# A change to a kernel

A Trainium2 kernel in Tile for eight cores. Each change is traced through the code before it is run; then its result is given, and at the end why.

## The inputs

From the reference program:

~~~python
D_MODEL = 1024
BATCH = 1
SEQ = 256
DEPTH = 2
HEAD_DIM = 64
N_HEADS_DIFF = 8
N_HEADS_MOBA = 8
DIFF_HALF = HEAD_DIM // 2
MOBA_BLOCK = 256
MOBA_TOPK = 3
MOBA_Q_CHUNK = 64
ATTN_Q_BLOCK = 128
GMLP_CHUNK = 128
GMLP_GROUPS = 8
GMLP_WIDTH = 512
CONV_CH = 512
CONV_KERNEL = 31
D_FF = -(-8 * D_MODEL // (3 * 256)) * 256
ROPE_THETA = 10000.0
EPS = 1e-6
N_EVEN = (DEPTH + 1) // 2
N_ODD = DEPTH // 2
EVEN_IN = 3 * N_HEADS_DIFF * HEAD_DIM + 3 * N_HEADS_MOBA * HEAD_DIM
EVEN_OUT = (N_HEADS_DIFF + N_HEADS_MOBA) * HEAD_DIM
ODD_IN = 2 * GMLP_WIDTH + 2 * CONV_CH
ODD_OUT = GMLP_WIDTH + CONV_CH
kernel_name = "hybrid_diffattn_moba_gmlp_conformer_block"
_first_inputs = setup_float32
_narrow_inputs = setup_float32
~~~

The reference program's inputs, by name, type and shape, before any split over the cores:

~~~text
x: bfloat16 [1, 256, 1024]
attn_norm_g: bfloat16 [2, 1024]
ffn_norm_g: bfloat16 [2, 1024]
ffn_w_in: bfloat16 [2, 1024, 5632]
ffn_w_out: bfloat16 [2, 2816, 1024]
even_w_in: bfloat16 [1, 1024, 3072]
even_w_out: bfloat16 [1, 1024, 1024]
diff_q_norm_g: bfloat16 [1, 32]
diff_k_norm_g: bfloat16 [1, 32]
diff_lambda_q1: bfloat16 [1, 32]
diff_lambda_k1: bfloat16 [1, 32]
diff_lambda_q2: bfloat16 [1, 32]
diff_lambda_k2: bfloat16 [1, 32]
diff_subln_g: bfloat16 [1, 64]
moba_q_norm_g: bfloat16 [1, 64]
moba_k_norm_g: bfloat16 [1, 64]
odd_w_in: bfloat16 [1, 1024, 2048]
odd_b_in: bfloat16 [1, 2048]
odd_w_out: bfloat16 [1, 1024, 1024]
gmlp_ln_g: bfloat16 [1, 512]
gmlp_ln_b: bfloat16 [1, 512]
gmlp_w_s: bfloat16 [1, 8, 128, 128]
gmlp_b_s: bfloat16 [1, 8, 128]
conv_w: bfloat16 [1, 31, 512]
conv_b: bfloat16 [1, 512]
conv_ln_g: bfloat16 [1, 512]
conv_ln_b: bfloat16 [1, 512]
~~~

## The kernel

This version passes the check below. Parts that the changes do not touch are left out, as marked.

~~~python
import math
import numpy as np
import ml_dtypes
import concourse.bass as bass
from concourse import mybir
BF = mybir.dt.bfloat16
F16 = mybir.dt.float16
F32 = mybir.dt.float32
AF = mybir.ActivationFunctionType
ALU = mybir.AluOpType
AX = mybir.AxisListType
G8 = [list(range(8))]
EPS = 1e-6
# ... lines 14 to 16 left out
    A = ("core_a", "core_b", "hbm")
# ... lines 18 to 27 left out
        "conv_ln_g": (None, A),
        "conv_ln_b": (None, A),
    }
def _rope(dim):
    inv = 1.0 / (10000.0 ** (np.arange(0, dim, 2, dtype=np.float32) / np.float32(dim)))
    ang = np.arange(256, dtype=np.float32)[:, None] * inv[None, :].astype(np.float32)
    return np.cos(ang).astype(np.float32), np.sin(ang).astype(np.float32)
# ... lines 35 to 42 stand in the diff
    ET = mybir.EngineType
    with tc.sbuf_pool(name="sb", bufs=1) as sb, tc.psum_pool(name="ps", bufs=1) as ps:
        cnt = [0]
        def T(shape, dt, name):
            cnt[0] += 1
            return sb.tile(shape, dt, name=f"{name}_{cnt[0]}")
        def B(h, bank, dt=F32):
            cnt[0] += 1
            n = 512 if dt == F32 else 1024
            return ps.tile([128, n], dt, name=f"p{bank}{h}_{cnt[0]}", tag=f"{bank}{h}", bufs=1)
        last = {}
        def MM(out, lhsT, rhs, start, stop):
            last["pe"] = PE.matmul(out, lhsT, rhs, start=start, stop=stop)
        def TR(out, in_, ident):
            last["pe"] = PE.transpose(out, in_, ident)
        x_in = ins["x"][0]
        xr = [T([128, 1024], BF, f"xr{h}") for h in range(2)]
# ... lines 60 to 67 stand in the diff
        mneg, mnegT = mneg2[:, 128:256], mnegT2[:, 128:256]
        lamv = T([128, 4, 32], BF, "lamv")
        xres = T([128, 2, 128], BF, "xres")
        wo = [T([128, 8, 128], BF, f"wo{l}") for l in range(2)]
        sg = T([64, 1], BF, "sg")
        gown = T([128, 3], BF, "gown")
        fi = [T([128, 8, 2, 352], BF, f"fi{l}") for l in range(2)]
# ... lines 75 to 81 left out
        idn = np.eye(128, dtype=np.float32)
        c16 = np.zeros((128, 704), np.float32)
        msk = np.where(np.arange(128)[None, :] <= np.arange(128)[:, None], 0.0, NEG)
        c16[:, 128:256] = msk
        c16[:, 384:512] = msk.T
        c16[:, 512:640] = np.triu(np.ones((128, 128)))
        c16[:, 640:704] = np.tile(np.eye(64), (2, 1))
# ... lines 89 to 94 stand in the diff
            if depth and len(thr) >= depth:
                tc.add_manual_dep(i.ins, thr[-depth].ins.name, SYNC, reason="bounded loads in flight")
            if gate is not None:
                tc.add_manual_dep(i.ins, gate.ins.name, SYNC, reason="load placed beside arithmetic")
            thr.append(i)
        def load_start():
            A.dma_start(out=xr[0][:], in_=x_in[0:128, :])
            pid = SP.partition_id()
# ... lines 103 to 123 stand in the diff
        def load_xres(pid):
            load(xres[:], x_in.rearrange("(h p) c -> p h c", p=128)[:, :, bass.ds(pid * 128, 128)])
        def load_sg():
            load(sg[:], ins["diff_subln_g"][0].rearrange("(p o) -> p o", o=1))
        def load_wo(l, nm, **kw):
            for j in range(2):
                load(wo[l][64 * j:64 * j + 64], ins[nm][0, 512 * j:512 * j + 512].rearrange("(r p) c -> p r c", p=64), **kw)
        def load_gown(pid, **kw):
            load(gown[:, 0:2], ins["ffn_norm_g"].rearrange("l p -> p l")[bass.ds(pid * 128, 128), :], **kw)
            load(gown[:, 2:3], ins["attn_norm_g"][1].rearrange("(p o) -> p o", o=1)[bass.ds(pid * 128, 128), :], **kw)
        def load_fi(l, gu, k0, n, pid, **kw):
            src = ins["ffn_w_in"][l].rearrange("(k p) c -> p k c", p=128)
            load(fi[l][:, k0:k0 + n, gu, :], src[:, k0:k0 + n, bass.ds(pid * 352 + 2816 * gu, 352)], **kw)
        def load_fo(l, j, **kw):
            n = (128, 128, 96)[j]
            load(fo[l][0:n, j, :], ins["ffn_w_out"][l, 128 * j:128 * j + n, :], **kw)
        def load_ow(j, pid, **kw):
# ... lines 141 to 146 stand in the diff
            load(bsv[:], ins["gmlp_b_s"][0, 0].rearrange("(p o) -> p o", o=1))
            load(ob[:], ins["odd_b_in"].rearrange("o (g c) -> o g c", g=4)[0:1, :, bass.ds(pid * 64, 64)].partition_broadcast(128))
            for j, nm in enumerate(("gmlp_ln_g", "gmlp_ln_b", "conv_ln_g", "conv_ln_b", "conv_b")):
                load(lnp[:, j, :], ins[nm][0:1, :].partition_broadcast(128))
        epsc = T([128, 1], F32, "eps")
        epsr = T([128, 1], F32, "epsr")
        eps2 = T([128, 2], F32, "eps2")
        nhalf = T([128, 2], F32, "nhalf")
        ones = T([128, 128], BF, "ones")
        wz = T([128, 512], BF, "wz")
# ... lines 157 to 168 stand in the diff
        def setup0():
            for m in (1.0, 4.0):
                V.memset(eps8[m][:], m * EPS / 8)
            V.memset(wz[:], 0.0)
            V.memset(epsc[:], EPS)
            V.memset(epsr[:], EPS ** 0.5)
            V.memset(eps2[:, 0:1], 4 * EPS)
            V.memset(eps2[:, 1:2], EPS)
            V.memset(nhalf[:], -0.5)
# ... lines 178 to 212 stand in the diff
            ls = T([128, 2], F32, "ls")
            PL.tensor_mul(lt[:], lamv[:, 0:4:2, :], lamv[:, 1:4:2, :])
            for j in range(2):
                A.activation(lj[:, j, :], lt[:, j, :], AF.Copy, accum_out=ls[:, j:j + 1])
            le = st[0]["le"] = T([128, 2], F32, "le")
            A.activation(le[:], ls[:], AF.Exp)
        def lam_setup2():
            le = st[0]["le"]
            PL.tensor_sub(nlam[:], le[:, 1:2], le[:, 0:1])
            PL.tensor_scalar_add(nlam[:], nlam[:], -(0.8 - 0.6 * math.exp(0.0)))
        sgc = T([128, 1], F32, "sgc")
        def small_setup():
            PL.memset(sgc[64:128], 1.0)
            PL.tensor_scalar_mul(sgc[0:64], sg[:], 1.0 - (0.8 - 0.6 * math.exp(0.0)))
            PL.tensor_copy(gownf[:], gown[:])
            PL.tensor_copy(cf[:], idb)
        def warm(h, bank, n, cols=512):
            w = B(h, bank)
            for _ in range(n):
                MM(w[:, 0:cols], wz[:, 0:128], wz[:, 0:cols], True, True)
        class Half:
            def __init__(self, rc, n):
                self.rc, self.n = rc, n
            def __getitem__(self, _):
                return self.rc[:, self.n]
        class Cols:
            def __init__(self, al, n):
                self.al, self.n = al, n
            def __getitem__(self, _):
                return self.al[:, :, self.n, :]
        box = {}
        for h in range(2):
            for nm in ("ao", "hxa", "rc0", "hxb", "do", "hxc", "rc1", "al"):
                if nm == "rc1":
                    rc = T([128, 2, 8, 64], BF, f"{nm}{h}")
                    for n in range(2):
                        box[f"{nm}{h}{n}"] = Half(rc, n)
                elif nm == "al":
                    al = T([128, 8, 2, 64], BF, f"{nm}{h}")
                    for n in range(2):
                        box[f"{nm}{h}{n}"] = Cols(al, n)
                else:
                    box[f"{nm}{h}"] = T([128, 8, 128], BF, f"{nm}{h}")
            for nm in ("ssa", "ssb", "ssc"):
                box[f"{nm}{h}"] = T([128, 8, 1], F32, f"{nm}{h}")
# ... lines 258 to 266 left out
        AGP = "R p f -> S p R f"
        st = [{}, {}]
        def transpose_x(h):
            s = st[h]
            s["hT"] = T([128, 8, 128], F16, f"hT{h}")
            s["pa"], s["pb"] = B(h, "a", BF), B(h, "b", BF)
            for k in range(8):
                TR((s["pa"], s["pb"])[k // 4][:, 128 * (k % 4):128 * (k % 4) + 128], xr[h][:, 128 * k:128 * k + 128], idb)
        def evac_x(h, j):
            s = st[h]
            p = (s["pa"], s["pb"])[j][:, 0:512].rearrange("p (k s) -> p k s", k=4)
            V.tensor_mul(s["hT"][:, 4 * j:4 * j + 4, :], p, gaf[:, 4 * j:4 * j + 4].unsqueeze(2).to_broadcast([128, 4, 128]))
        def xstat(h):
            s = st[h]
            junk = T([128, 1024], BF, "junk")
            ss = T([128, 2], F32, "ss")
            A.activation(junk[:], xr[h][:], AF.Square, accum_out=ss[:, 0:1])
# ... lines 284 to 298 stand in the diff
            for k in range(8):
                MM(pv[:, 0:128], s["hT"][:, k, :], wi[:, k, 4:6, :], k == 0, k == 7)
# ... lines 301 to 387 stand in the diff
                MM(s["S"][0][:, 0:512], idb, bm(mneg2, 2), True, False)
                MM(s["S"][1][:, 0:256], idb, mneg2, True, False)
# ... lines 390 to 414 stand in the diff
            s["dg"] = T([128, 3, 128], BF, "dg")
            if h == 0:
                V.tensor_reduce(nm[:], s["S"][0][:, 0:384].rearrange("p (m k) -> p m k", m=3), axis=AX.X, op=ALU.max, negate=True)
            else:
                V.tensor_reduce(nm[:, 0:2], s["S"][0][:].rearrange("p (m k) -> p m k", m=2), axis=AX.X, op=ALU.max, negate=True)
        def smax2(h):
            s = st[h]
            nm, dg = s["nm"], s["dg"]
            if h == 0:
                A.activation(dg[:, 2, :], idb, AF.Copy, scale=nm[:, 2:3])
                for m in range(2):
                    V.tensor_scalar_mul(dg[:, m, :], idb, nm[:, m:m + 1])
            else:
                A.activation(dg[:, 1, :], idb, AF.Copy, scale=nm[:, 1:2])
                V.tensor_scalar_mul(dg[:, 0, :], idb, nm[:, 0:1])
                V.tensor_reduce(nm[:, 2:3], s["S"][1][:, 0:256], axis=AX.X, op=ALU.max, negate=True)
                V.tensor_scalar_mul(dg[:, 2, :], idb, nm[:, 2:3])
        def expo(h):
            s = st[h]
            if h == 0:
                s["P"] = T([128, 3, 128], BF, "P0")
                MM(s["E"][0][:, 0:384], ones[:], s["dg"][:].rearrange("p m q -> p (m q)"), False, True)
                A.activation(s["P"][:].rearrange("p m q -> p (m q)"), s["E"][0][:, 0:384], AF.Exp)
            else:
                s["P"] = [T([128, 2, 2, 128], BF, "P1"), T([128, 2, 128], BF, "P2")]
                for b in range(2):
                    MM(s["E"][0][:, 256 * b:256 * b + 256], ones[:], s["dg"][:, 0:2, :].rearrange("p m q -> p (m q)"), False, b == 1)
                for b in range(2):
                    MM(s["E"][1][:, 128 * b:128 * b + 128], ones[:], s["dg"][:, 2, :], False, b == 1)
                A.activation(s["P"][0][:].rearrange("p b m q -> p (b m q)"), s["E"][0][:], AF.Exp)
# ... lines 445 to 451 stand in the diff
                        w = s["P"][:, m, :]
                    else:
                        w = s["P"][0][:, b, m, :] if m < 2 else s["P"][1][:, b, :]
                    MM(po[:, 65 * m:65 * m + 65], w, vt[b][:, m // 2, :], b == 0, b == h)
        def post_a(h):
            s = st[h]
            po = s["po"][:, 0:195].rearrange("p (m d) -> p m d", m=3)
            l1, l2, l3 = (po[:, m, 64:65] for m in range(3))
# ... lines 460 to 467 left out
            s["l"] = (po, l2, l3, ll, rl, zj)
            V.tensor_mul(c[:], l1, nlam[:])
            V.tensor_scalar_mul(ll[:], epsr[:], l1)
            V.tensor_scalar_mul(a1[:], po[:, 0, 0:64], l2)
            V.tensor_scalar(out=ll[:], in0=ll[:], scalar1=l2, scalar2=None, op0=ALU.mult)
            V.scalar_tensor_tensor(out=z[:], in0=po[:, 1, 0:64], scalar=c[:], in1=a1[:], op0=ALU.mult, op1=ALU.add)
        def post_a2(h):
            s = st[h]
            po, l2, l3, ll, rl, zj = s["l"]
            z, es = s["z"], s["es"]
            V.tensor_mul(es[:, 3:4], ll[:], ll[:])
            V.scalar_tensor_tensor(out=zj[:], in0=z[:], scalar=1.0, in1=z[:], op0=ALU.mult, op1=ALU.mult, accum_out=es[:, 0:1])
            V.reciprocal(rl[:], l3)
            A.activation(es[:, 1:2], es[:, 0:1], AF.Ln, scale=1.0 / 64, bias=es[:, 3:4])
            A.activation(es[:, 2:3], es[:, 1:2], AF.Exp, scale=-0.5)
            A.activation(s["o"][:, 64:128], po[:, 2, 0:64], AF.Copy, scale=rl[:])
        def post_b(h):
# ... lines 485 to 487 left out
        def send_o(h, bank):
            s = st[h]
            pt = B(h, bank, BF)
            TR(pt[:, 0:128], s["o"][:], idb)
            s["poT"] = pt
        def send_o2(h, stream):
# ... lines 494 to 496 left out
            if stream == "ao" and h:
                V.tensor_scalar_mul(oT[:], pt[:, 0:128], sgc[:])
            elif stream == "ao":
                A.activation(oT[:], pt[:, 0:128], AF.Copy, scale=sgc[:])
            else:
                V.tensor_copy(oT[:], pt[:, 0:128])
            s["ao"] = gather(f"{stream}{h}", oT[:], AGP)
        def publish_a(h, key, gcol):
# ... lines 505 to 509 left out
        def publish_s(h, key):
# ... lines 511 to 513 left out
            A.activation(s["sqx"][:], px[:, 0:128], AF.Square)
        def publish_x(h, key):
# ... lines 516 to 518 left out
            A.activation(s["xT"][:], px[:, 0:128], AF.Copy)
        def publish_b(h, key):
            s = st[h]
            pss = B(h, "b")
            MM(pss[:, 0:1], s["sqx"][:], ones[:, 0:1], True, True)
            sv = T([128, 1], F32, "sv")
            V.tensor_copy(sv[:], pss[:, 0:1])
            s["ssx"] = gather(f"ss{key}{h}", sv[:], AGP)
        def publish_add(h, key, gcol):
# ... lines 528 to 535 left out
            A.activation(s["sqx"][:], s["xT"][:], AF.Square)
        def rnorm(h, mul):
# ... lines 538 to 540 left out
            V.scalar_tensor_tensor(out=vj[:], in0=s["ssx"][:].rearrange("p r o -> p (r o)"), scalar=mul / 1024,
                                   in1=eps8[mul][:], op0=ALU.mult, op1=ALU.add, accum_out=v[:])
            s["r"] = T([128, 1], F32, "rr")
            PL.tensor_tensor(out=s["r"][:], in0=v[:], in1=nhalf[:, 0:1], op=ALU.pow)
        def out_proj(h, l, res=True):
            s = st[h]
            px = s["px"] = B(h, "a")
            if l == 0:
                MM(px[:, 0:128], xres[:, h, :], idb, True, False)
            elif res:
                MM(px[:, 0:128], cf[:], s["xT"][:], True, False)
            for r in range(8):
                MM(px[:, 0:128], wo[l][:, r, :], s["ao"][:, r, :], not res and r == 0, r == 7)
        FC = ((0, 128), (128, 128), (256, 96))
        def ffn_g(h, l, j):
            s = st[h]
            if j == 0:
                s["pg"] = [B(h, b) for b in ("abc", "cba")[h]]
                s["t1"] = [T([128, n], BF, "t1") for _, n in FC]
            c0, n = FC[j]
            for k in range(8):
                MM(s["pg"][j][:, 0:n], s["hx"][:, k, :], fi[l][:, k, 0, c0:c0 + n], k == 0, k == 7)
        def ffn_r(h):
            s = st[h]
            s["dr"] = T([128, 128], BF, "dr")
            V.tensor_scalar(out=s["dr"][:], in0=idb, scalar1=s["r"][:], scalar2=s["r"][:], op0=ALU.mult, op1=ALU.mult)
        def ffn_gl(h, j):
# ... lines 568 to 570 left out
            A.activation(th[:], s["pg"][j][:, 0:n], AF.Tanh, scale=s["r"][:])
            V.scalar_tensor_tensor(out=s["t1"][j][:], in0=th[:], scalar=1.0, in1=s["pg"][j][:, 0:n], op0=ALU.add, op1=ALU.mult)
        def ffn_t(h, p):
            s = st[h]
            if p == 0:
                s["pt"] = [B(h, "ac"[h]), B(h, "b")]
                for j in range(2):
                    MM(s["pt"][0][:, 128 * j:128 * j + 128], s["t1"][j][:], s["dr"][:], True, True)
            else:
                MM(s["pt"][1][0:96, 0:128], s["t1"][2][:], s["dr"][:], True, True)
        def ffn_t2(h, p):
            s = st[h]
            if p == 0:
                s["tT"] = [T([128, 256], F32, "tT"), T([128, 128], F32, "tTb")]
                A.activation(s["tT"][0][:], s["pt"][0][:, 0:256], AF.Copy)
            else:
                A.activation(s["tT"][1][0:96], s["pt"][1][0:96, 0:128], AF.Copy)
# ... lines 588 to 619 left out
                V.tensor_copy(y, s["py"][0][:])
# ... lines 621 to 665 left out
        def odd_setup_dw():
            cwt = st[0]["cwt"]
            PL.tensor_mul(dw[:], i2.unsqueeze(1).to_broadcast([128, 16, 64]), cwt[:].unsqueeze(2).to_broadcast([128, 16, 64]))
        def odd_setup_b():
            pr = B(1, "d")
            MM(pr[:, 0:1], wmT[:], ones[:, 0:1], True, True)
            rs = T([128, 1], F32, "rsm")
            V.tensor_scalar_mul(rs[:], pr[:, 0:1], 0.5)
            bsf = T([128, 1], F32, "bsf")
            V.tensor_scalar_mul(bsf[:], bsv[:], 0.5)
            V.tensor_scalar(out=Bt[:], in0=lnp[:, 1, :], scalar1=rs[:], scalar2=bsf[:], op0=ALU.mult, op1=ALU.add)
        def odd_setup_c():
            PL.tensor_scalar_mul(g0h[:], lnp[:, 0, :], 0.5)
            PL.tensor_scalar_mul(lnh[:], lnp[:, 2:4, :], 0.5)
            PL.tensor_scalar_mul(cb2[:], lnp[:, 4, :], 2.0)
        def odd_proj(h, k0=0, k1=8):
            s = st[h]
            if k0 == 0:
                s["pp"] = B(h, "a")
            pp = s["pp"]
            for k in range(k0, k1):
                MM(pp[:, 0:256], s["hx"][:, k, :], ow[:, k, :, :], k == 0, k == 7)
        def odd_p(h):
            s = st[h]
            pp, r = s["pp"], s["r"]
            p = s["p"] = [T([128, 128], F32, "podd") for _ in range(2)]
            obf = ob[:].rearrange("p g c -> p (g c)")
            V.scalar_tensor_tensor(out=p[1][:], in0=pp[:, 128:256], scalar=r[:], in1=obf[:, 128:256], op0=ALU.mult, op1=ALU.add)
            t2 = T([128, 64], F32, "t2")
            A.activation(t2[:], p[1][:, 64:128], AF.Tanh, scale=0.5)
            s["t2"] = t2
        def odd_pb(h):
            s = st[h]
            obf = ob[:].rearrange("p g c -> p (g c)")
            V.scalar_tensor_tensor(out=s["p"][0][:], in0=s["pp"][:, 0:128], scalar=s["r"][:], in1=obf[:, 0:128], op0=ALU.mult, op1=ALU.add)
        def odd_p2(h):
# ... lines 702 to 704 left out
            V.scalar_tensor_tensor(out=c2[:], in0=t2[:].unsqueeze(1).to_broadcast([128, 2, 64]), scalar=1.0,
                                   in1=p[1][:, 0:64].unsqueeze(1).to_broadcast([128, 2, 64]), op0=ALU.add, op1=ALU.mult)
        def odd_p3(h):
# ... lines 708 to 710 left out
            A.activation(ga_[:], p[0][:], AF.Square, scale=math.sqrt(0.044715))
            s["ga"] = ga_
        def odd_p4(h):
# ... lines 714 to 716 left out
            V.scalar_tensor_tensor(out=gb_[:], in0=ga_[:], scalar=1.0, in1=p[0][:], op0=ALU.add, op1=ALU.mult)
            s["gb"] = gb_
        def odd_gt(h):
            s = st[h]
            s["gt"] = T([128, 128], F32, "get")
            A.activation(s["gt"][:], s["gb"][:], AF.Tanh, scale=math.sqrt(2.0 / math.pi))
        def odd_ct(h):
            s = st[h]
            pl, pu = B(h, "b", BF), B(h, "c", BF)
            TR(pl[:, 0:128], s["c2"][:].rearrange("p a b -> p (a b)"), idb)
            TR(pu[:, 0:128], s["c2"][:].rearrange("p a b -> p (a b)"), idb)
            t0 = 128 * h
            V.tensor_copy(cbuf[0:64, 30 + t0:158 + t0], pl[0:64, 0:128])
            A.activation(cbuf[64:128, 14 + t0:142 + t0], pu[64:128, 0:128], AF.Copy)
        def odd_gel(h):
# ... lines 732 to 734 left out
            V.scalar_tensor_tensor(out=gl[:], in0=s["gt"][:], scalar=1.0, in1=s["p"][0][:], op0=ALU.add, op1=ALU.mult)
# ... lines 736 to 739 left out
            PL.tensor_mul(s["uG"][:], gl[:, 0:64], g0h[:])
            PL.tensor_mul(s["uB"][:], gl[:, 0:64], Bt[:])
        def odd_conv(h):
            s = st[h]
            t0 = 128 * h
            pc = s["pc"] = B(h, "d")
            for k in range(16):
                MM(pc[:, 0:64], cbuf[:, t0 + k:t0 + k + 128], dw[:, k, :], k == 0, k == 15)
        def odd_cv(h):
# ... lines 749 to 752 left out
            s["rb"] = gather(f"bs{h}", s["bs"][:], "R p g f -> S p g R f")
        def odd_stat(h):
            s = st[h]
            s["mv"] = T([128, 2, 2], F32, "mv")
            for g in range(2):
                V.bn_aggr(out=s["mv"][:, g, :], in_=s["rb"][:, g].rearrange("p a b -> p (a b)"))
            s["rs"] = T([128, 2], F32, "rs")
            ve = T([128, 2], F32, "ve")
            V.tensor_scalar_add(ve[:], s["mv"][:, :, 1], 4 * EPS)
            s["ve"] = ve
            s["yg"] = T([128, 64], F32, "yg")
            V.scalar_tensor_tensor(out=s["yg"][:], in0=s["cv"][:], scalar=s["mv"][:, 1, 0:1], in1=lnh[:, 0, :], op0=ALU.subtract, op1=ALU.mult)
        def odd_sp(h):
            s = st[h]
            PL.tensor_tensor(out=s["rs"][:], in0=s["ve"][:], in1=nhalf[:], op=ALU.pow)
        def odd_fin(h):
            s = st[h]
            z = T([128, 64], BF, "z")
            V.tensor_scalar(out=z[:], in0=s["gl"][:, 64:128], scalar1=s["mv"][:, 0, 0:1], scalar2=s["rs"][:, 0:1], op0=ALU.subtract, op1=ALU.mult)
            s["z1"] = z
        def odd_fin1(h):
# ... lines 774 to 777 left out
            V.scalar_tensor_tensor(out=y[:], in0=s["yg"][:], scalar=s["rs"][:, 1:2], in1=lnh[:, 1, :], op0=ALU.mult, op1=ALU.add)
# ... lines 779 to 781 left out
        def odd_pz(h):
            s = st[h]
            s["pz"] = B(h, "b")
            MM(s["pz"][:, 0:64], wmT[:], s["z1"][:], True, True)
        def odd_fin2(h):
# ... lines 787 to 792 left out
            V.scalar_tensor_tensor(out=o[:, 64:128], in0=yt[:], scalar=1.0, in1=y[:], op0=ALU.add, op1=ALU.mult)
            V.tensor_add(o[:, 0:64], cg[:], s["uB"][:])
        steps = []
        def at(t, fn, *a, **kw):
            steps.append((t, len(steps), lambda: fn(*a, **kw)))
        def both(ts, fn, *a, **kw):
            for h in range(2):
                if ts[h] is not None:
                    at(ts[h], fn, h, *a, **kw)
        env = {}
        def begin():
            env["pid"] = load_start()
            setup0()
        def gains():
# ... lines 807 to 812 stand in the diff
            for gu in range(2):
                for k in range(0, 8, 4):
                    load_fi(0, gu, k, 4, pid)
# ... lines 816 to 827 stand in the diff
                load_wo(1, "odd_w_out", gate=gate)
            elif n == 2:
                for k in range(0, 8, 2):
                    load_fi(1, 0, k, 2, pid, gate=gate)
            elif n == 3:
                for k in range(0, 8, 2):
                    load_fi(1, 1, k, 2, pid, gate=gate)
            else:
                for j in ((0, 2), (1,))[n - 4]:
                    load_fo(1, j, gate=gate)
# ... lines 838 to 936 stand in the diff
                at(u + (0.09, -0.125 if l else -0.195)[h], rnorm, h, 4.0)
                at(u + 0.100, ffn_g, h, l, 0)
                at(u + 0.110, ffn_r, h)
                at(u + 0.125, ffn_gl, h, 0)
                at(u + 0.130, ffn_g, h, l, 1)
                at(u + 0.140, ffn_gl, h, 1)
# ... lines 943 to 961 left out
        at(30.210, out_proj, 1, 0)
        at(30.235, publish_a, 1, "a", 0)
        at(30.262, publish_s, 1, "a")
        at(30.720, publish_x, 1, "a")
        at(30.655, publish_b, 1, "a")
        at(30.656, burst, 1)
        at(30.66, odd_setup_a)
        at(31.136, burst, 2)
# ... lines 970 to 972 left out
        at(31.705, publish_b, 0, "b")
        at(31.707, burst, 3)
# ... lines 975 to 995 left out
        nx(publish_a, 1, "b", 2)
        nx(publish_s, 1, "b")
        nx(odd_stat, 0)
        nx(publish_x, 1, "b")
        nx(odd_sp, 0)
        nx(publish_b, 1, "b")
        nx(burst, 4)
# ... lines 1003 to 1010 left out
        nx(burst, 5)
        nx(odd_p, 1)
        nx(send_o, 0, "c")
        nx(send_o2, 0, "do")
# ... lines 1015 to 1023 left out
        nx(out_proj, 0, 1)
        w(2, 0, "c")
        nx(publish_a, 0, "c", 1)
        nx(publish_s, 0, "c")
        nx(odd_stat, 1)
        nx(publish_x, 0, "c")
        nx(publish_b, 0, "c")
# ... lines 1031 to 1036 left out
        at(50.155, send_o, 1, "c")
        at(50.156, send_o2, 1, "do")
        ffn(50.0, 1)
        at(50.360, out_proj, 1, 1, False)
        at(50.560, publish_add, 1, "c", 1)
        at(50.710, publish_b, 1, "c")
        at(59.0, sum_last, 0)
        at(60.0, sum_last, 1)
        with tc.manual_schedule(engines={ET.PE, ET.Activation, ET.DVE, ET.Pool, ET.SP}):
            with tc.collective(replica_groups=G8, shared_outs=[t[:] for t in box.values()], sems=len(box), stream="all") as cc:
                col["cc"] = cc
                for _, _, fn in sorted(steps, key=lambda s: (s[0], s[1])):
                    fn()
~~~

## The check

Each version is built for the chip and then run in the instruction-level simulator with its race detector on. The run must end, and the outputs must be finite and agree with the reference within bounds. A version can fail by a data race, a semaphore race, a deadlock, NaN or inf, wrong values, a read of memory that it has not written, or a refusal by the build. The simulator fills memory that was never written with NaN and refuses most reads of bytes that still belong to an earlier tile. Tile gives a tile its slot at its first write; tiles of one tag take their slots in the order in which the code first writes them, while other ready work may be reordered; a deadlock over slots is found when the kernel is built.

## Change 1, to the kernel above

~~~diff
--- before.py
+++ after.py
@@ -35,8 +35,16 @@
 def _tables():
     c32, s32 = _rope(32)
     c64, s64 = _rope(64)
-    t = np.concatenate([c32, -s32, s32, c64, -s64, s64], 1)
-    return np.ascontiguousarray(t.reshape(2, 128, 144).transpose(1, 0, 2).reshape(128, 288).astype(np.float32))
+    t = [np.concatenate([x32, x32, x32, x32, x64, x64], 1).T for x32, x64 in ((c32, c64), (s32, s64))]
+    t = np.stack(t, 1).reshape(128, 2, 2, 128)
+    return np.ascontiguousarray(t.transpose(0, 2, 1, 3).reshape(128, 512).astype(np.float32))
+def _rotate():
+    p = np.zeros((128, 128), np.float32)
+    for o, w in ((0, 16), (32, 16), (64, 32)):
+        for j in range(w):
+            p[o + w + j, o + j] = -1.0
+            p[o + j, o + w + j] = 1.0
+    return p.astype(np.float16)
 def kernel(tc, ins, outs):
     nc = tc.nc
     V, A, PE, PL, SP = nc.vector, nc.scalar, nc.tensor, nc.gpsimd, nc.sync
@@ -60,8 +68,9 @@
         idt = T([128, 128], BF, "idt")
         idb = idt[:]
         wi = T([128, 8, 6, 64], BF, "wi")
-        gn = T([128, 192], BF, "gn")
-        tab = [T([128, 144], F32, f"tab{h}") for h in range(2)]
+        gr = T([2, 128], BF, "gr")
+        tab = [T([128, 2, 128], F32, f"tab{h}") for h in range(2)]
+        rot = T([128, 128], F16, "rot")
         ga8 = T([8, 128], BF, "ga8")
         cst = T([128, 704], BF, "cst")
         mneg2, mnegT2, triu, i2 = cst[:, 0:256], cst[:, 256:512], cst[:, 512:640], cst[:, 640:704]
@@ -89,6 +98,7 @@
         id_d = nc.inline_tensor(idn.astype(ml_dtypes.bfloat16), name="cid")
         cb_d = nc.inline_tensor(c16.astype(ml_dtypes.bfloat16), name="cbf")
         tab_d = nc.inline_tensor(_tables(), name="ctab")
+        rot_d = nc.inline_tensor(_rotate(), name="crot")
         thr = []
         def load(out, in_, depth=0, gate=None):
             i = SP.dma_start(out=out, in_=in_)
@@ -103,21 +113,23 @@
             A.dma_start(out=idt[:], in_=id_d[:])
             A.dma_start(out=ga8[:], in_=ins["attn_norm_g"][0].rearrange("(k p) -> k p", p=128))
             wsrc = ins["even_w_in"][0].rearrange("(k p) (g c) -> p k g c", p=128, g=6)
-            segs = [0, 3, 1, 4, 2, 5]
+            segs = [1, 4, 0, 3, 2, 5]
             ld = lambda j: load(wi[:, :, j, :], wsrc[:, :, segs[j], bass.ds(pid * 64, 64)])
             ld(0)
-            for o, w, nm in ((0, 32, "diff_q_norm_g"), (32, 32, "diff_k_norm_g"), (64, 64, "moba_q_norm_g"), (128, 64, "moba_k_norm_g")):
-                PL.dma_start(out=gn[:, o:o + w], in_=ins[nm][0:1, :].partition_broadcast(128))
+            for i, c in enumerate("kq"):
+                A.dma_start(out=gr[i:i + 1, 0:64].rearrange("o (m d) -> o m d", m=2),
+                            in_=ins[f"diff_{c}_norm_g"][0:1, :].unsqueeze(1).to_broadcast([1, 2, 32]))
+                A.dma_start(out=gr[i:i + 1, 64:128], in_=ins[f"moba_{c}_norm_g"][0:1, :])
             A.preload_act_table_set("natural_log_exp_and_others")
-            ld(1)
+            for j in range(1, 4):
+                ld(j)
+            load(tab[0][:], tab_d[:, 0:256].rearrange("p (i s) -> p i s", i=2))
+            load(rot[:], rot_d[:])
+            load(cst[:, 0:512], cb_d[:, 0:512])
             load(xr[1][:], x_in[128:256, :])
-            load(tab[0][:], tab_d[:, 0:144])
-            ld(2)
-            ld(3)
-            load(tab[1][:], tab_d[:, 144:288])
             ld(4)
             ld(5)
-            load(cst[:], cb_d[:])
+            load(tab[1][:], tab_d[:, 256:512].rearrange("p (i s) -> p i s", i=2))
             for j, nm in enumerate(("diff_lambda_q1", "diff_lambda_k1", "diff_lambda_q2", "diff_lambda_k2")):
                 load(lamv[:, j, :], ins[nm][0:1, :].partition_broadcast(128))
             return pid
@@ -141,6 +153,7 @@
             osrc = ins["odd_w_in"][0].rearrange("(k p) (g c) -> p k g c", p=128, g=4)
             load(ow[:, :, j, :], osrc[:, :, j, bass.ds(pid * 64, 64)], **kw)
         def load_odd_small(pid):
+            load(cst[:, 512:704], cb_d[:, 512:704])
             load(cw[0:16, 0:64], ins["conv_w"][0, 0:16, :])
             load(cw[0:15, 64:128], ins["conv_w"][0, 16:31, :])
             load(ws[:], ins["gmlp_w_s"][0, 0])
@@ -157,12 +170,13 @@
         gaf = T([128, 8], F32, "gaf")
         idh = T([128, 128], F16, "idh")
         cf = T([128, 128], F32, "cf")
-        qz = [T([128, 3, 128], F16, f"qz{h}") for h in range(2)]
-        kT = T([128, 256], F16, "kT")
+        KQ = T([128, 4, 128], F16, "KQ")
+        Bo = T([128, 128], BF, "Bo")
+        Lc = T([128, 128], BF, "Lc")
+        scl = T([128, 1], F32, "scl")
+        gkq = T([128, 2], F32, "gkq")
         vt = [T([128, 2, 65], BF, f"v{h}") for h in range(2)]
         cbuf = T([128, 290], BF, "cbuf")
-        gs = T([128, 192], BF, "gs")
-        CS = [[[T([128, 2, 64], F32, f"CS{h}{i}{k}") for k in range(2)] for i in range(2)] for h in range(2)]
         nlam = T([128, 1], F32, "nlam")
         gownf = T([128, 3], F32, "gownf")
         eps8 = {m: T([128, 8], F32, "eps8") for m in (1.0, 4.0)}
@@ -178,35 +192,15 @@
             V.memset(cw[:], 0.0)
             V.memset(cbuf[:], 0.0)
             V.memset(ones[:], 1.0)
+            V.memset(Bo[:], 0.0)
+            for o, w in ((0, 32), (32, 32), (64, 64)):
+                V.memset(Bo[o:o + w, o:o + w], 1.0)
+            V.memset(Lc[:, 0:64], 32.0)
+            V.memset(Lc[:, 64:128], 64.0)
+            V.memset(scl[0:64], 32 ** -0.5)
+            V.memset(scl[64:128], 1.0 / 8)
             for h in range(2):
                 V.memset(vt[h][:, :, 64:65], 1.0)
-                V.memset(qz[h][:], 0.0)
-        def setup_gs(kind):
-            w, o = ((32, 0), (64, 64))[kind]
-            v = lambda t: t[:, o:o + 2 * w].rearrange("p (q f j) -> p q f j", q=2, f=2)
-            for f in range(2):
-                PL.tensor_copy(v(gs)[:, :, f, :], v(gn)[:, :, 1 - f, :])
-        def setup_cs(h, i, kind, eng):
-            t = tab[h]
-            g = (gn, gs)[i]
-            c = CS[h][i][kind]
-            if kind == 0:
-                for q in range(2):
-                    o = c[:, q, :].rearrange("p (m f j) -> p m f j", m=2, f=2)
-                    g0 = g[:, 32 * q:32 * q + 32].rearrange("p (m f j) -> p m f j", m=1, f=2).to_broadcast([128, 2, 2, 16])
-                    if i == 0:
-                        t0 = t[:, 0:16].rearrange("p (m f j) -> p m f j", m=1, f=1).to_broadcast([128, 2, 2, 16])
-                    else:
-                        t0 = t[:, 16:48].rearrange("p (m f j) -> p m f j", m=1, f=2).to_broadcast([128, 2, 2, 16])
-                    eng.tensor_mul(o, g0, t0)
-            else:
-                o = c[:].rearrange("p q (f j) -> p q f j", f=2)
-                g0 = g[:, 64:192].rearrange("p (q f j) -> p q f j", q=2, f=2)
-                if i == 0:
-                    t0 = t[:, 48:80].rearrange("p (q f j) -> p q f j", q=1, f=1).to_broadcast([128, 2, 2, 32])
-                else:
-                    t0 = t[:, 80:144].rearrange("p (q f j) -> p q f j", q=1, f=2).to_broadcast([128, 2, 2, 32])
-                eng.tensor_mul(o, g0, t0)
         def lam_setup():
             lt = T([128, 2, 32], F32, "lt")
             lj = T([128, 2, 32], F32, "lj")
@@ -284,15 +278,16 @@
             A.activation(ss[:, 1:2], ss[:, 0:1], AF.Ln, scale=1.0 / 1024, bias=epsc[:])
             s["rx"] = T([128, 1], F32, "rx")
             A.activation(s["rx"][:], ss[:, 1:2], AF.Exp, scale=-0.5)
-            s["e2"] = T([128, 2], F32, "e2")
-            for j, f in enumerate((32 ** 0.5, 8.0)):
-                PL.tensor_scalar(out=s["e2"][:, j:j + 1], in0=ss[:, 0:1], scalar1=f * EPS / 1024, scalar2=f * EPS * EPS, op0=ALU.mult, op1=ALU.add)
-        def qkv(h):
-            s = st[h]
-            pq = s["pq"] = B(h, "c")
-            for q in range(2):
-                for k in range(8):
-                    MM(pq[:, 128 * q:128 * q + 128], s["hT"][:, k, :], wi[:, k, 2 * q:2 * q + 2, :], k == 0, k == 7)
+            e = T([128, 1], F32, "e2")
+            PL.tensor_scalar(out=e[:], in0=ss[:, 0:1], scalar1=EPS / 1024, scalar2=EPS * EPS, op0=ALU.mult, op1=ALU.add)
+            s["De"] = T([128, 128], BF, "De")
+            PL.tensor_scalar_mul(s["De"][:], idb, e[:])
+        def qk(h, i):
+            s = st[h]
+            p = B(h, "ca"[i])
+            s["pkq"] = [*s.get("pkq", ()), p]
+            for k in range(8):
+                MM(p[:, 0:128], wi[:, k, 2 * i:2 * i + 2, :].rearrange("p j c -> p (j c)"), s["hT"][:, k, :], k == 0, k == 7)
         def vproj(h):
             s = st[h]
             pv = s["pv"] = B(h, "d")
@@ -301,87 +296,51 @@
         def vevac(h):
             s = st[h]
             A.activation(vt[h][:, :, 0:64], s["pv"][:, 0:128].rearrange("p (m d) -> p m d", m=2), AF.Copy, scale=s["rx"][:])
-        kd = lambda z, kind: z.rearrange("p (q c) -> p q c", q=2)[:, :, 64 * kind:64 * kind + 64]
-        dv = lambda z, hf: z.rearrange("p q (m d) -> p q m d", m=2)[:, :, :, 16 * hf:16 * hf + 16]
-        mv = lambda z, hf: z[:, :, 32 * hf:32 * hf + 32]
-        def rope_a(h):
-            s = st[h]
-            pq = s["pq"]
-            s["sq"] = T([128, 256], F32, "sq")
-            s["rb"] = [T([128, 2, 64], F32, f"rb{k}") for k in range(2)]
-            A.activation(s["sq"][:], pq[:, 0:256], AF.Square)
-        def rope_a2(h):
-            s = st[h]
-            s["pqs"] = T([128, 256], F32, "pqs")
-            if h == 0:
-                s["pqs"] = [T([128, 2, 64], F32, "pqs")]
-                A.activation(s["pqs"][0][:], kd(s["pq"][:, 0:256], 0), AF.Copy)
-            else:
-                t = T([128, 256], F32, "pqs")
-                A.activation(t[:], s["pq"][:, 0:256], AF.Copy)
-                s["pqs"] = [kd(t[:], 0), kd(t[:], 1)]
-        def rope_ra(h):
-            s = st[h]
-            s["ra"] = [T([128, 2, 64], F32, f"ra{k}") for k in range(2)]
-            for k in range(2):
-                V.tensor_mul(s["ra"][k][:], kd(s["pq"][:, 0:256], k), CS[h][0][k][:])
-        def rope_b(h):
-            s = st[h]
-            s6 = s["s6"] = T([128, 2, 3], F32, "s6")
-            sq2 = s["sq"][:].rearrange("p (q c) -> p q c", q=2)
-            V.reduce_sum(s6[:, :, 0:2], sq2[:, :, 0:64].rearrange("p q (m d) -> p q m d", m=2), axis=AX.X)
-            V.reduce_sum(s6[:, :, 2:3], sq2[:, :, 64:128].unsqueeze(2), axis=AX.X)
-        def rope_c(h):
-            s = st[h]
-            pq, s6 = s["pq"], s["s6"]
-            l6 = T([128, 2, 3], F32, "l6")
-            A.activation(l6[:, :, 0:2], s6[:, :, 0:2], AF.Ln, scale=32 ** -0.5, bias=s["e2"][:, 0:1])
-            A.activation(l6[:, :, 2:3], s6[:, :, 2:3], AF.Ln, scale=1.0 / 8, bias=s["e2"][:, 1:2])
-            s["r6"] = T([128, 2, 3], F32, "r6")
+        def rope_sq(h, i):
+            s = st[h]
+            p = s["pkq"][i]
+            if i == 0:
+                s["sq"] = [T([128, 128], BF, "sq") for _ in range(2)]
+            A.activation(s["sq"][i][:], p[:, 0:128], AF.Square)
+        def rope_ab(h, i):
+            s = st[h]
+            p = s["pkq"][i]
+            if i == 0:
+                s["ab"] = [[T([128, 128], F16, "rab") for _ in range(2)] for _ in range(2)]
+            for j in range(2):
+                V.scalar_tensor_tensor(out=s["ab"][i][j][:], in0=p[:, 0:128], scalar=gkq[:, i:i + 1], in1=tab[h][:, j, :],
+                                       op0=ALU.mult, op1=ALU.mult)
+        def rope_e(h):
+            s = st[h]
+            s["pss"] = B(h, "b")
+            MM(s["pss"][:, 0:256], Lc[:], bm(s["De"][:], 2), True, False)
+        def rope_ss(h, i):
+            s = st[h]
+            MM(s["pss"][:, 128 * i:128 * i + 128], Bo[:], s["sq"][i][:], False, i == 1)
+        def rope_rot(h):
+            s = st[h]
+            s["pr"] = B(h, "c")
+            for i in range(2):
+                o = s["pr"][:, 128 * i:128 * i + 128]
+                MM(o, idh[:], s["ab"][i][0][:], True, False)
+                MM(o, rot[:], s["ab"][i][1][:], False, True)
+        def rope_r(h):
+            s = st[h]
+            l6 = T([128, 256], F32, "l6")
+            A.activation(l6[:], s["pss"][:, 0:256], AF.Ln, scale=scl[:])
+            s["r6"] = T([128, 256], F32, "r6")
             A.activation(s["r6"][:], l6[:], AF.Exp, scale=-0.5)
-        def rope_rb(h):
-            s = st[h]
-            for hf in range(2):
-                PL.tensor_mul(dv(s["rb"][0][:], hf), dv(s["pqs"][0][:], 1 - hf), dv(CS[h][1][0][:], hf))
-            if h == 1:
-                for hf in range(2):
-                    PL.tensor_mul(mv(s["rb"][1][:], hf), mv(s["pqs"][1][:], 1 - hf), mv(CS[h][1][1][:], hf))
-        def rope_rbm(h):
-            s = st[h]
-            for hf in range(2):
-                V.tensor_mul(mv(s["rb"][1][:], hf), mv(kd(s["pq"][:, 0:256], 1), 1 - hf), mv(CS[h][1][1][:], hf))
-        def rope_add(h, k):
-            s = st[h]
-            (V, PL)[h].tensor_add(s["ra"][k][:], s["ra"][k][:], s["rb"][k][:])
         def rope_d(h):
             s = st[h]
-            r6 = s["r6"]
-            s["qk"] = T([128, 256], F16, "qk")
-            qk = s["qk"][:]
-            V.tensor_mul(kd(qk, 0).rearrange("p q (m d) -> p q m d", m=2),
-                         s["ra"][0][:].rearrange("p q (m d) -> p q m d", m=2),
-                         r6[:, :, 0:2].unsqueeze(3).to_broadcast([128, 2, 2, 32]))
-            V.tensor_mul(kd(qk, 1), s["ra"][1][:], r6[:, :, 2:3].to_broadcast([128, 2, 64]))
-        def tq(h):
-            s = st[h]
-            pk, pq = B(h, "a", F16), B(h, "b", F16)
-            TR(pq[:, 0:128], s["qk"][:, 0:128], idh[:])
-            TR(pk[:, 0:128], s["qk"][:, 128:256], idh[:])
-            TR(pk[:, 128:256], s["qk"][:, 0:128], idh[:])
-            s["pqT"], s["pkT"] = pq, pk
-        def tq2(h):
-            s = st[h]
-            pq, pk = s["pqT"], s["pkT"]
-            V.tensor_copy(qz[h][0:32, 0, :], pq[0:32, 0:128])
-            A.activation(kT[:, 128 * h:128 * h + 128], pk[:, 0:128], AF.Copy)
-            V.tensor_copy(qz[h][32:64, 1, :], pq[32:64, 0:128])
-            A.activation(qz[h][64:128, 2, :], pk[64:128, 128:256], AF.Copy)
+            V.tensor_mul(KQ[:, h:4:2, :], s["pr"][:, 0:256].rearrange("p (i s) -> p i s", i=2),
+                         s["r6"][:].rearrange("p (i s) -> p i s", i=2))
+        MR = ((0, 32), (32, 64), (64, 128))
         def bm(t, n):
             return t.unsqueeze(1).to_broadcast([128, n, t.shape[1]])
         def smask(h):
             s = st[h]
             if h == 0:
-                s["S"] = [B(0, "c")]
+                s["S"] = [B(0, "a")]
                 MM(s["S"][0][:, 0:384], idb, bm(mneg, 3), True, False)
             else:
                 s["S"] = [B(1, "c"), B(1, "d")]
@@ -390,25 +349,27 @@
         def scores(h):
             s = st[h]
             if h == 0:
-                for m in range(3):
-                    MM(s["S"][0][:, 128 * m:128 * m + 128], qz[0][:, m, :], kT[:, 0:128], False, m == 2)
+                for m, (a, b) in enumerate(MR):
+                    MM(s["S"][0][:, 128 * m:128 * m + 128], KQ[a:b, 2, :], KQ[a:b, 0, :], False, m == 2)
             else:
-                for m in range(3):
-                    MM(s["S"][m // 2][:, 256 * (m % 2):256 * (m % 2) + 256], qz[1][:, m, :], kT[:], False, m > 0)
+                for m, (a, b) in enumerate(MR):
+                    MM(s["S"][m // 2][:, 256 * (m % 2):256 * (m % 2) + 256], KQ[a:b, 3, :], KQ[a:b, 0:2, :].rearrange("p h s -> p (h s)"), False, m > 0)
         def scoresT(h):
             s = st[h]
             if h == 0:
-                s["E"] = [B(0, "a")]
+                s["E"] = [B(0, "b")]
                 MM(s["E"][0][:, 0:384], idb, bm(mnegT, 3), True, False)
-                MM(s["E"][0][:, 0:384], kT[:, 0:128], qz[0][:].rearrange("p m q -> p (m q)"), False, False)
+                for m, (a, b) in enumerate(MR):
+                    MM(s["E"][0][:, 128 * m:128 * m + 128], KQ[a:b, 0, :], KQ[a:b, 2, :], False, False)
             else:
                 s["E"] = [B(1, "a"), B(1, "b")]
                 mt = mnegT2.rearrange("p (b q) -> p b q", b=2).unsqueeze(2)
                 MM(s["E"][0][:, 0:512], idb, mt.to_broadcast([128, 2, 2, 128]), True, False)
                 MM(s["E"][1][:, 0:256], idb, mnegT2, True, False)
-                for b in range(2):
-                    MM(s["E"][0][:, 256 * b:256 * b + 256], kT[:, 128 * b:128 * b + 128], qz[1][:, 0:2, :].rearrange("p m q -> p (m q)"), False, False)
-                    MM(s["E"][1][:, 128 * b:128 * b + 128], kT[:, 128 * b:128 * b + 128], qz[1][:, 2, :], False, False)
+                for m, (x, y) in enumerate(MR):
+                    for b in range(2):
+                        o = s["E"][m // 2][:, 256 * b + 128 * m:256 * b + 128 * m + 128] if m < 2 else s["E"][1][:, 128 * b:128 * b + 128]
+                        MM(o, KQ[x:y, b, :], KQ[x:y, 3, :], False, False)
         def smax(h):
             s = st[h]
             nm = s["nm"] = T([128, 3], F32, "nm")
@@ -445,7 +406,7 @@
                 A.activation(s["P"][1][:].rearrange("p b q -> p (b q)"), s["E"][1][:, 0:256], AF.Exp)
         def pvm(h):
             s = st[h]
-            po = s["po"] = B(h, "b" if h == 0 else "c")
+            po = s["po"] = B(h, "c")
             for m in range(3):
                 for b in range(h + 1):
                     if h == 0:
@@ -807,6 +768,11 @@
             pg = B(1, "d", BF)
             TR(pg[:, 0:8], ga8[:], idb[0:8, 0:8])
             V.tensor_copy(gaf[:], pg[:, 0:8])
+        def gains_kq():
+            pg = B(1, "d", BF)
+            TR(pg[:, 0:2], gr[:], idb[0:2, 0:2])
+            V.tensor_copy(gkq[:], pg[:, 0:2])
+            V.tensor_copy(idh[:], idb)
         def loads1():
             pid = env["pid"]
             load_wo(0, "even_w_out")
@@ -816,12 +782,14 @@
                     if gu == 0:
                         (load_sg() if k else load_xres(pid))
             load_gown(pid)
-            for j in range(3):
-                load_fo(0, j)
-            load_odd_small(pid)
         def burst(n):
             pid, gate = env["pid"], last["pe"]
-            if n == 0:
+            if n == 6:
+                for j in range(2):
+                    load_fo(0, j, gate=gate)
+            elif n == 0:
+                load_fo(0, 2, gate=gate)
+                load_odd_small(pid)
                 for j in (3, 2, 0, 1):
                     load_ow(j, pid, gate=gate)
             elif n == 1:
@@ -838,99 +806,88 @@
         W = lambda t, n, h=0, bank="d": at(t, warm, h, bank, n)
         at(8.7, begin)
         W(8.8, 6)
-        at(11.8, transpose_x, 0)
-        at(11.9, gains)
-        W(12.7, 3)
-        at(12.0, xstat, 0)
-        at(13.1, evac_x, 0, 0)
-        at(13.7, evac_x, 0, 1)
-        at(13.8, loads1)
-        at(14.0, setup_gs, 0)
-        at(14.1, transpose_x, 1)
-        at(14.2, xstat, 1)
-        at(14.3, evac_x, 1, 0)
-        at(14.4, evac_x, 1, 1)
-        W(14.5, 2)
-        at(14.15, setup_cs, 0, 1, 0, PL)
-        at(14.18, setup_gs, 1)
-        at(14.19, setup_cs, 0, 1, 1, PL)
-        at(15.0, lambda: V.tensor_copy(idh[:], idb))
-        at(15.1, qkv, 0)
-        at(15.8, setup_cs, 0, 0, 0, V)
-        at(15.81, setup_cs, 0, 0, 1, V)
-        at(16.0, setup_cs, 1, 1, 0, PL)
-        at(16.01, setup_cs, 1, 1, 1, PL)
-        at(16.5, qkv, 1)
-        at(16.65, rope_a, 0)
-        at(16.7, rope_ra, 0)
-        at(16.9, rope_a2, 0)
-        at(17.0, rope_b, 0)
-        at(17.2, rope_rb, 0)
-        at(17.4, rope_a, 1)
-        at(17.45, rope_rbm, 0)
-        W(17.5, 1)
-        at(17.6, rope_c, 0)
-        at(17.75, lam_setup)
-        at(15.82, setup_cs, 1, 0, 0, V)
-        at(15.83, setup_cs, 1, 0, 1, V)
-        at(17.8, rope_add, 0, 1)
-        at(17.9, rope_add, 0, 0)
-        at(18.1, vproj, 0)
-        at(17.7, rope_a2, 1)
-        at(18.2, rope_d, 0)
-        at(18.25, vproj, 1)
-        at(18.3, smask, 0)
-        at(18.4, vevac, 0)
-        at(18.45, rope_rb, 1)
-        at(18.5, tq, 0)
-        at(18.55, rope_b, 1)
-        at(18.8, tq2, 0)
-        at(18.85, rope_ra, 1)
-        at(18.9, vevac, 1)
-        at(19.0, rope_c, 1)
-        at(19.5, scores, 0)
-        at(19.6, scoresT, 0)
-        at(19.7, smax, 0)
-        at(19.75, smax2, 0)
-        at(19.9, lam_setup2)
-        at(19.95, small_setup)
-        W(20.0, 2)
-        at(19.1, rope_add, 1, 0)
-        at(19.15, rope_add, 1, 1)
-        at(20.4, rope_d, 1)
-        at(20.7, expo, 0)
-        at(21.85, tq, 1)
-        at(20.75, smask, 1)
-        at(21.86, tq2, 1)
-        at(21.8, pvm, 0)
-        at(21.9, scores, 1)
-        at(22.0, post_a, 0)
-        at(22.3, scoresT, 1)
-        at(22.5, post_a2, 0)
-        W(22.6, 1)
-        W(23.9, 1, 0, "b")
-        at(22.9, post_b, 0)
-        at(22.7, smax, 1)
-        at(23.3, smax2, 1)
-        at(23.8, send_o, 0, "d")
-        at(24.0, send_o2, 0, "ao")
-        at(24.1, expo, 1)
-        W(24.5, 2)
-        at(25.0, pvm, 1)
-        W(25.1, 1)
-        at(25.15, out_proj, 0, 0)
-        at(25.25, publish_a, 0, "a", 0)
-        W(25.16, 3, 0, "b")
-        at(27.07, burst, 0)
-        at(25.2, post_a, 1)
-        at(25.26, publish_s, 0, "a")
-        at(25.3, post_a2, 1)
-        at(25.265, publish_x, 0, "a")
-        at(25.31, publish_b, 0, "a")
-        at(25.5, post_b, 1)
-        at(26.56, send_o, 1, "c")
-        at(26.7, send_o2, 1, "ao")
-        at(27.8, lambda: A.preload_act_table_set("exp_and_others"))
+        at(11.70, gains)
+        at(11.75, transpose_x, 0)
+        at(11.8, xstat, 0)
+        at(12.5, evac_x, 0, 0)
+        at(13.1, evac_x, 0, 1)
+        at(13.2, loads1)
+        W(12.9, 2)
+        at(13.3, gains_kq)
+        at(13.8, qk, 0, 0)
+        at(13.9, rope_e, 0)
+        W(14.0, 1)
+        at(14.4, rope_sq, 0, 0)
+        at(14.5, rope_ab, 0, 0)
+        at(14.7, qk, 0, 1)
+        at(14.8, rope_ss, 0, 0)
+        W(14.9, 1)
+        at(15.2, rope_sq, 0, 1)
+        at(15.3, rope_ab, 0, 1)
+        at(15.4, rope_ss, 0, 1)
+        at(15.5, rope_r, 0)
+        at(15.6, rope_rot, 0)
+        at(15.7, smask, 0)
+        W(15.8, 2)
+        at(16.5, transpose_x, 1)
+        at(16.51, xstat, 1)
+        at(16.6, rope_d, 0)
+        at(16.7, evac_x, 1, 0)
+        at(17.1, scores, 0)
+        at(17.2, scoresT, 0)
+        at(17.4, smax, 0)
+        at(17.5, smax2, 0)
+        at(17.55, lam_setup)
+        at(17.6, evac_x, 1, 1)
+        at(17.62, vproj, 0)
+        W(17.65, 1)
+        at(17.7, vevac, 0)
+        at(18.3, expo, 0)
+        at(18.4, lam_setup2)
+        at(18.41, small_setup)
+        at(18.9, qk, 1, 0)
+        at(18.91, rope_e, 1)
+        at(18.93, rope_sq, 1, 0)
+        at(19.0, pvm, 0)
+        at(19.05, qk, 1, 1)
+        at(19.1, vproj, 1)
+        at(19.2, rope_ab, 1, 0)
+        at(19.3, post_a, 0)
+        at(19.35, rope_ss, 1, 0)
+        at(19.4, rope_sq, 1, 1)
+        at(19.45, rope_ss, 1, 1)
+        at(19.5, post_a2, 0)
+        at(19.6, rope_ab, 1, 1)
+        at(19.7, rope_r, 1)
+        at(19.8, rope_rot, 1)
+        at(19.85, smask, 1)
+        at(20.0, post_b, 0)
+        at(20.1, send_o, 0, "d")
+        at(20.2, send_o2, 0, "ao")
+        at(19.75, vevac, 1)
+        at(20.3, rope_d, 1)
+        at(20.4, scores, 1)
+        at(20.5, scoresT, 1)
+        at(20.6, smax, 1)
+        at(20.7, smax2, 1)
+        at(20.8, burst, 6)
+        at(20.9, expo, 1)
+        at(21.0, pvm, 1)
+        at(21.1, post_a, 1)
+        at(21.2, post_a2, 1)
+        W(21.3, 1)
+        at(21.4, out_proj, 0, 0)
+        at(21.45, burst, 0)
+        W(21.5, 2, 0, "b")
+        at(21.6, publish_a, 0, "a", 0)
+        at(21.7, publish_s, 0, "a")
+        at(21.8, publish_x, 0, "a")
+        at(21.9, publish_b, 0, "a")
+        at(22.0, post_b, 1)
+        W(22.1, 2, 0, "b")
+        at(22.2, send_o, 1, "c")
+        at(22.3, send_o2, 1, "ao")
+        at(22.4, lambda: A.preload_act_table_set("exp_and_others"))
         def ffn(t, l):
             for h in range(2):
                 u = t + h
~~~

### Trace

1. Inventory by hunk.
   - Tables: `_tables` becomes channel-major [128,512], and a `_rotate` matrix is added.
   - Tiles: `gr` [2,128], `tab` [128,2,128] and `rot` replace `gn` and the old tables.
   - `load_start`: `segs` is reordered, and gains, tables and `cst` halves are loaded. `cst[:,512:704]` moves to `load_odd_small`.
   - `KQ`, `Bo`, `Lc`, `scl`, `gkq` replace `qz`, `kT`, `CS`, `gs`.
   - `qk` and `rope_*` produce k and q already transposed, in banks c, a, b, c.
   - `scores` and `scoresT` contract over partition slices `MR`.
   - `pvm(0)` moves to c. Bursts and the step timetable from 11.7 up to `def ffn` change.

2. Table and rotation. `.T` gives [128,256], stacked to [128,2,256], viewed [128,2,2,128], then transposed to [p,h,i,s]. `tab_d[:, 0:256]` viewed "p (i s)" is therefore half 0 with cos, then sin. Channel widths are 4*16 + 2*32 = 128. With `p[o+w+j, o+j] = -1`, the product rot.T @ ab1 gives -x2·sin in the first half and +x1·sin in the second. This is the rotation required.

3. Weight order. `segs = [1, 4, 0, 3, 2, 5]` makes slots 0:2 the k segments, 2:4 q and 4:6 v. `qk(h,0)` reads 0:2, and gain column 0 is "k" from `enumerate("kq")`. `vproj` still reads 4:6. The names agree. `KQ[:, h:4:2, :]` writes slots 0,2 for h=0 and 1,3 for h=1, and scores read q at 2 or 3 and k at 0 or 0:2.

4. Normalisation. `Lc` times `De` gives 32e in partitions 0:64 and 64e in 64:128, and `Bo` adds the block sums of squares. Ln with `scl` 32^-0.5 or 1/8 takes ss/sqrt(32) + sqrt(32)·e or ss/8 + 8·e, whose second terms are the removed `e2` biases. Values agree apart from bf16 rounding of the squares.

5. Are all new operands written first? `gkq` and `idh` come from `gains_kq` at 13.3, before 14.5 and 15.6. `Bo`, `Lc` and `scl` are in `setup0`. `rot` and `tab[0]` are DMA tiles whose readers carry Tile dependencies. The printed later work that uses the tail of `cst` is at 30.66 or after, and that tail's load is issued in `burst(0)` at 21.45. The uses of `triu` themselves are in lines left out.

6. Operand legality. `rope_ab` has one PSUM tensor input, `pkq`, and an SBUF `tab`. `rope_d` has PSUM `pr` and SBUF `r6`. Pool touches only SBUF in the new lines. The `gr` transpose writes two bf16 columns, an even count. Slices start at 0, 32 and 64, which are allowed row positions. No refusal follows.

7. Slots for half 0, one buffer per tag. a0: transpose, `qk(0,1)`, S. b0: transpose, `pss`, E. c0: `qk(0,0)`, `pr`, `po`. Each successor's writer follows the predecessor's readers: `evac_x` at 12.5/13.1 before 13.9 and 14.7, `rope_ab` 14.5 before `rope_rot` 15.6, `rope_r` 15.5 before `scoresT` 17.2.

8. Two orders look inverted. `W(17.65, 1)` takes d0 before `vevac(0)` at 17.7 is traced. Does PE wait for ever? `vevac` is on ScalarE and needs `vproj` at 17.62, earlier on PE, and `rx`, so it can run while PE waits.
   `smask(1)` at 19.85 takes c1, while `pr` of half 1 is read by `rope_d(1)` at 20.3. `rope_d` needs `rope_rot` (19.8, earlier on PE) and `rope_r` (ScalarE, 19.7). The `send_o2(0)` between them that waits on the later PE `send_o` shows ScalarE work for h=0, so VectorE is not blocked by the printed lines. No cycle closes there; only wasted time is visible, and lines inside `post_b` and `send_o2` are left out.

9. Accumulation flags. `rope_e` starts all 256 columns, and `rope_ss` adds without start. In `rope_rot` group i=1 starts after group i=0 has ended, so clearing the bits loses nothing. The mask matmul starts the S and E banks and every later matmul adds. These flags are sound if the matmuls land one at a time.

10. Do they land one at a time? `scores(0)` loops `MR = ((0, 32), (32, 64), (64, 128))`:
    - m=0 uses `KQ[0:32, 2, :]` and `KQ[0:32, 0, :]`, writing S[0] columns 0:128;
    - m=1 uses partitions 32:64, writing columns 128:256;
    - m=2 uses 64:128, writing columns 256:384.
    All three target the one tile `B(0, "a")`, one 2 KiB bank on all four quadrants. The removed `qz` zero-padded the query, so every contraction used all 128 rows.

11. Row position follows the operands' start partition, so m=0, 1 and 2 occupy disjoint row groups. On the TensorE page the Trainium skill says that such tiles run concurrently, starting about 4 ns apart. Each streams 128 columns, about 53 ns warm, so the streams overlap. Pc-ordered completion does not help, because collision concerns the cycles in between.

12. The PSUM page of the Trainium skill states that different row tiles may not access the same bank at the same time, that software must keep them apart, and that two such writes of one tiling mode into one bank × quadrant raise the collision error at four or more columns. Here there are 128. Does any line order them? The three MMs are consecutive on PE, with no semaphore and no instruction of another engine between. Tile gives two TensorE instructions queue order only, which does not cover different row tiles, and no manual dependency is added in `MM`.

13. The same pattern repeats. `scoresT(0)` writes E[0] from three row groups. `scores(1)` writes S[0] from rows 0:32 and 32:64. `scoresT(1)` writes E[0] from m=0 then m=1. S[1] and E[1] of half 1 see only rows 64:128, plus full-height matmuls that share those rows.

14. Bursts. `burst(6)` gates on the last PE instruction traced, at 20.5, and `burst(0)` on one at 21.4. Both gates precede the loads, and `fo` and odd weights are needed later. Nothing fails there.

15. Weighing. The arithmetic, shapes and slot order hold as printed. The unordered row-tile writes into one PSUM bank in `scores(0)` come first and occur on every schedule, since the three matmuls are adjacent. The slot inversions of step 8 are the lesser risk. The expected failure is a PSUM bank conflict between TensorE writes of different row tiles, with some doubt about whether the detector models this pair.

Verdict before the run: it fails with a data race (chance of passing: 27 in 100).

### Result

The version failed with a data race.

~~~text
concourse.bass_interp.WorkerRaceCondition: Worker process crashed during simulation: 1 (exit code 1), 2 (exit code 1), 3 (exit code 1), 4 (exit code 1), 5 (exit code 1), 6 (exit code 1), 7 (exit code 1), 8 (exit code 1)
Worker 1 raised bass_rust.PsumBankConflict: PSUM bank conflict (core 0): PE WRITE(pa0_105_326) and the earlier PE WRITE(pa0_105_326) both use PSUM bank 2, partitions 0-31, and nothing orders them: the earlier instruction is PE instruction #110 and engine PE is only synchronized with PE instructions through #86. PSUM collision: two Tensor Engine matmuls from different row tiles (stationary operands at SBUF partitions 0 and 32, tiling mode 32x128) write the same PSUM bank quadrant (partitions 0-127 and 0-127) without ordering. The PE array runs different row tiles of one tiling mode concurrently [cut]
Prior Instruction I-354 :  PE Matmult out=[dt.float32@pa0_105_326_set:[[512, 128], [1, 128]]] in=[dt.float16@KQ_36_135_set:[[512, 32], [1, 128]], dt.float16@KQ_36_135_set+256:[[512, 32], [1, 128]]] start_tensor_calc=False stop_tensor_calc=False tile_size=(32, 128) tile_position=(0, 0) ldweights=False  layer=timed_kernel
Current Instruction I-355 :  PE Matmult out=[dt.float32@pa0_105_326_set+128:[[512, 128], [1, 128]]] in=[dt.float16@KQ_36_135_set+16384:[[512, 32], [1, 128]], dt.float16@KQ_36_135_set+16640:[[512, 32], [1, 128]]] start_tensor_calc=False stop_tensor_calc=False tile_size=(32, 128) tile_position=(32, 0) ldweights=False  layer=timed_kernel
Prior Instruction Traceback:
File "kernel.py", line 1006, in kernel
fn()
File "kernel.py", line 758, in <lambda>
steps.append((t, len(steps), lambda: fn(*a, **kw)))
File "kernel.py", line 353, in scores
MM(s["S"][0][:, 128 * m:128 * m + 128], KQ[a:b, 2, :], KQ[a:b, 0, :], False, m == 2)
~~~

## Trying a fix

Steps 10 to 13 found this: I-354 and I-355 are m=0 and m=1 of `scores(0)`, row tiles at partitions 0 and 32, both into `pa0_105_326`, bank 2. Full-height contractions are needed; zero-padded queries supply them in both `scores` and `scoresT`, keeping the transposed production.

~~~diff
--- before.py
+++ after.py
@@ -171,5 +171,6 @@
         idh = T([128, 128], F16, "idh")
         cf = T([128, 128], F32, "cf")
-        KQ = T([128, 4, 128], F16, "KQ")
+        KQ = T([128, 2, 128], F16, "KQ")
+        qz = [T([128, 3, 128], F16, f"qz{h}") for h in range(2)]
         Bo = T([128, 128], BF, "Bo")
         Lc = T([128, 128], BF, "Lc")
@@ -202,4 +203,5 @@
             for h in range(2):
                 V.memset(vt[h][:, :, 64:65], 1.0)
+                V.memset(qz[h][:], 0.0)
         def lam_setup():
             lt = T([128, 2, 32], F32, "lt")
@@ -333,6 +335,7 @@
         def rope_d(h):
             s = st[h]
-            V.tensor_mul(KQ[:, h:4:2, :], s["pr"][:, 0:256].rearrange("p (i s) -> p i s", i=2),
-                         s["r6"][:].rearrange("p (i s) -> p i s", i=2))
+            V.tensor_mul(KQ[:, h, :], s["pr"][:, 0:128], s["r6"][:, 0:128])
+            for m, (a, b) in enumerate(MR):
+                V.tensor_mul(qz[h][a:b, m, :], s["pr"][a:b, 128:256], s["r6"][a:b, 128:256])
         MR = ((0, 32), (32, 64), (64, 128))
         def bm(t, n):
@@ -350,9 +353,9 @@
             s = st[h]
             if h == 0:
-                for m, (a, b) in enumerate(MR):
-                    MM(s["S"][0][:, 128 * m:128 * m + 128], KQ[a:b, 2, :], KQ[a:b, 0, :], False, m == 2)
+                for m in range(3):
+                    MM(s["S"][0][:, 128 * m:128 * m + 128], qz[0][:, m, :], KQ[:, 0, :], False, m == 2)
             else:
-                for m, (a, b) in enumerate(MR):
-                    MM(s["S"][m // 2][:, 256 * (m % 2):256 * (m % 2) + 256], KQ[a:b, 3, :], KQ[a:b, 0:2, :].rearrange("p h s -> p (h s)"), False, m > 0)
+                for m in range(3):
+                    MM(s["S"][m // 2][:, 256 * (m % 2):256 * (m % 2) + 256], qz[1][:, m, :], KQ[:].rearrange("p h s -> p (h s)"), False, m > 0)
         def scoresT(h):
             s = st[h]
@@ -360,6 +363,5 @@
                 s["E"] = [B(0, "b")]
                 MM(s["E"][0][:, 0:384], idb, bm(mnegT, 3), True, False)
-                for m, (a, b) in enumerate(MR):
-                    MM(s["E"][0][:, 128 * m:128 * m + 128], KQ[a:b, 0, :], KQ[a:b, 2, :], False, False)
+                MM(s["E"][0][:, 0:384], KQ[:, 0, :], qz[0][:].rearrange("p m q -> p (m q)"), False, False)
             else:
                 s["E"] = [B(1, "a"), B(1, "b")]
@@ -367,8 +369,7 @@
                 MM(s["E"][0][:, 0:512], idb, mt.to_broadcast([128, 2, 2, 128]), True, False)
                 MM(s["E"][1][:, 0:256], idb, mnegT2, True, False)
-                for m, (x, y) in enumerate(MR):
-                    for b in range(2):
-                        o = s["E"][m // 2][:, 256 * b + 128 * m:256 * b + 128 * m + 128] if m < 2 else s["E"][1][:, 128 * b:128 * b + 128]
-                        MM(o, KQ[x:y, b, :], KQ[x:y, 3, :], False, False)
+                for b in range(2):
+                    MM(s["E"][0][:, 256 * b:256 * b + 256], KQ[:, b, :], qz[1][:, 0:2, :].rearrange("p m q -> p (m q)"), False, False)
+                    MM(s["E"][1][:, 128 * b:128 * b + 128], KQ[:, b, :], qz[1][:, 2, :], False, False)
         def smax(h):
             s = st[h]
~~~

Every score matmul then contracts 128 partitions, so no two row tiles meet in a bank; the zeros cancel the other components. `qz` adds 1536 bytes per partition and `KQ` gives back 512, less than the removed `CS` tiles held. The products stay in `rope_d`, so the slot order is unchanged. The remaining risk is a later fault in the new timetable or the bf16 sums of squares that the early stop hid. Chance of passing: 77 in 100.

The patched version passed the check.

The run confirms that the conflict is gone and that no later fault was hidden; the patched version was not run on a chip. The patch cures the fault and keeps the transposed production of k and q. It gives up the row-sliced contractions, and `rope_d` now makes four products instead of one. "Full-height contractions are needed" is false: separate banks or an ordering wait would also do. "The bf16 sums of squares" is inexact: the squares in `sq` are BF, but their sums are formed in the F32 tile `pss`. The hunks were not tested alone.

## Why change 1 failed

The deciding rule comes from both the Trainium skill's PSUM page and the message: different row tiles of one tiling mode may not write one bank × quadrant at the same time, and program order on PE does not prevent it. Before the change, the zero padding of `qz` protected these lines, since each contraction then used the one full-height row tile.

A chip should raise the error too: the PSUM page measured error 1004 at four or more columns, and here there are 128 (this kernel not run there).

The trace in hindsight. Steps 10 to 12 decided it: the partition slices of `MR`, one bank, and queue order that does not separate row tiles.

Step 1 is loose in listing "`cst` halves" under `load_start`, which loads only `cst[:, 0:512]`. Step 4 is false in "Values agree apart from bf16 rounding of the squares": `De` is also BF and `rab` is F16.

Step 11's "such tiles run concurrently" covers m=2 as well, whose tile has 64 rows. The message and the PSUM page establish only two tiles of one mode, so that pair, and with it part of step 13, stays open.

Step 5's "at 30.66 or after" is partly a guess, since the printed steps do not schedule `odd_setup_dw`. Step 8 rested on left-out lines. The patched version keeps its slot inversions, so they do not deadlock. The doubt whether the detector models the pair is settled: it does.

To carry over. When zero-padded full-height matmul operands are replaced by partition slices, list the row tile of each matmul that writes one PSUM bank × quadrant. Two that lie in different row tiles of one mode, with only queue order between them, need a wait or an explicit drain between them, outputs that share no bank × quadrant, or operands brought back to one row tile, as the zero padding does here.
